# A change to a kernel

A Trainium2 kernel in Tile. Each change is traced through the code before it is run; then its result is given, and at the end why.

## The inputs

From the reference program:

~~~python
D_MODEL = 1024
BATCH = 1
SEQ = 512
DEPTH = 1
D_RNN = D_MODEL
N_LRU_BLOCKS = 16
LRU_BLOCK = D_RNN // N_LRU_BLOCKS
CONV_WIDTH = 4
LRU_C = 8.0
N_HEADS = 16
HEAD_DIM = 64
N_KV_GROUPS = 4
HEADS_PER_GROUP = N_HEADS // N_KV_GROUPS
D_ATTN = N_HEADS * HEAD_DIM
D_KV = N_KV_GROUPS * HEAD_DIM
CMP_LEN = 32
CMP_STRIDE = 16
CMP_HIDDEN = 256
SEL_LEN = 64
SEL_TOPK = 16
WINDOW = 512
Q_BLOCK = 64
FORCE_SCORE = 1e4
R_SEL = SEL_LEN // CMP_STRIDE
R_CMP = CMP_LEN // CMP_STRIDE
ALIBI_MAX_BIAS = 8.0
D_FF = 2816
D_PLE = 256
NORM_EPS = 1e-6
_IN_SIZES = (D_RNN, D_RNN, D_ATTN, D_KV, D_KV, D_KV, D_KV, D_KV, D_KV, 3 * N_HEADS, D_MODEL, D_MODEL)
D_IN = sum(_IN_SIZES)
IN_SPLITS = tuple(int(c) for c in np.cumsum(_IN_SIZES)[:-1])
DEPTH_2 = 2
CTX_LEN = 256
GRID_W = 64
N_HEADS_2 = 8
N_KV_HEADS = 2
GQA = N_HEADS_2 // N_KV_HEADS
ATTN_WIDTH = N_HEADS_2 * HEAD_DIM
KV_WIDTH = N_KV_HEADS * HEAD_DIM
WINDOW_2 = 128
ATTN_BLOCK = 128
ATTN_SCALE = HEAD_DIM ** -0.5
CHUNK = 128
def setup_inputs(seed=0):
    out = dict(first_inputs(seed))
    for name, value in second_inputs(seed + 1).items():
        if name != "x":
            out[name + "_2"] = value
    return out
def setup_inputs(seed=0):
    import zlib
    import numpy as np
    out = dict(_drawn_inputs(seed))
    spreads = {}
    factors = {'lru_ba': 7.438,
     'lru_bx': 5.674,
     'cmp_pos_k': 26.358,
     'cmp_pos_v': 3.229,
     'ple_b_gate': 23.205,
     'attn_sink_2': 46.497,
     'gm_bs_2': 23.555,
     'b_rg_2': 5.25,
     'b_re_2': 15.719,
     'ctx_2': 3.009}
    for name, (base, spread) in spreads.items():
        noise = np.random.default_rng([zlib.crc32(name.encode()), seed]).standard_normal(out[name].shape)
        drawn = base * np.exp(spread * noise) if base else spread * noise
        out[name] = jnp.asarray(drawn.astype(out[name].dtype))
    for name, factor in factors.items():
        out[name] = (out[name] * factor).astype(out[name].dtype)
    return out
~~~

## The kernel

This version passes the check below. Parts that the changes do not touch are left out, as marked.

~~~python
import functools
import math
import types
from contextlib import ExitStack
from itertools import chain
import numpy as np
import concourse.bass as bass
import concourse.tile as tile
from concourse import mybir
from concourse.bass import ds
F32 = mybir.dt.float32
F32R = mybir.dt.float32r
# ... lines 13 to 16 left out
OP = mybir.AluOpType
AX = mybir.AxisListType
PSUM = bass.MemoryType.PSUM
S, D, T4 = 512, 1024, 4
# ... lines 21 to 28 left out
def constants():
# ... lines 30 to 44 left out
    cos, sin = np.cos(ang).astype(np.float32), np.sin(ang).astype(np.float32)
    c["cos"] = np.stack([cos, cos], -2).reshape(128, 4, 64)
    c["sin"] = np.stack([-sin, sin], -2).reshape(128, 4, 64)
    j = np.arange(384)[None, :]
    c["band"] = np.where((j >= p) & (j <= p + 256), 0.0, BIG).astype(np.float32)
# ... lines 50 to 61 left out
class Stream:
# ... lines 63 to 65 left out
    def raw(self, c):
        if c < len(self.aps) and c not in self.raws:
            self.raws[c] = self.k.wload(self.aps[c], 8, 256)
    def half(self, c, h):
        if c < self.nsplit and (c, h) not in self.done:
            k = self.k
            self.raw(c)
# ... lines 73 to 81 left out
    def take(self, c, h):
        c += self.base
        self.raw(c + 1)
# ... lines 85 to 88 left out
class Kern:
# ... lines 90 to 94 left out
    def nm(self, s):
        self.n += 1
        return f"{s}_{self.n}"
# ... lines 98 to 100 left out
    def rsqrt(self, pool, v, scale, eps):
        nc = self.nc
        n = v.shape[-1]
        w = pool.tile([128, n], F32, name=self.nm("rq"), tag="rq", bufs=2)
        nc.vector.tensor_scalar(w, v, scale, eps, op0=OP.mult, op1=OP.add)
        s = pool.tile([128, n], I32, name=self.nm("rs"), tag="rs", bufs=2)
        nc.vector.tensor_scalar(s, w.bitcast(I32), 1, None, op0=OP.logical_shift_right)
        y = pool.tile([128, n], F32, name=self.nm("ry"), tag="ry", bufs=4)
        nc.vector.tensor_scalar(y.bitcast(I32), s, -1.0, float(0x5F3759DF), op0=OP.mult, op1=OP.add)
        t = pool.tile([128, n], F32, name=self.nm("rt"), tag="rt", bufs=2)
        c = 1.0
        for _ in range(3):
            if n == 1:
                nc.vector.scalar_tensor_tensor(t, y, w, y, op0=OP.mult, op1=OP.mult)
            else:
                nc.vector.tensor_tensor(t, y, w, op=OP.mult)
                nc.vector.tensor_tensor(t, t, y, op=OP.mult)
            nc.vector.scalar_tensor_tensor(y, t, -3.0 * c * c, y, op0=OP.add, op1=OP.mult)
            c = -2.0 * c ** 3
        nc.vector.tensor_scalar(y, y, 1.0 / c, None, op0=OP.mult)
        return y
# ... lines 122 to 127 left out
    def split(self, hi, lo, src):
        self.nc.scalar.activation(hi, src, AF.Copy)
        self.nc.vector.tensor_tensor(lo, src, hi.bitcast(F32), op=OP.subtract)
    def wload(self, ap, kt, cols):
        raw = self.wraw.tile([128, kt, cols], F32, name=self.nm("wr"), tag="wr")
        d = self.nc.sync.dma_start(raw, ap.rearrange("(k p) c -> p k c", p=128))
# ... lines 134 to 136 left out
        return raw
    def wchunk(self, ap, kt, cols, pool=None, raw=None):
        raw = self.wload(ap, kt, cols) if raw is None else raw
# ... lines 140 to 142 left out
        for k in range(0, kt, step):
            hi = pool.tile([128, step, cols], F32R, name=self.nm("wh"), tag="wh")
            lo = pool.tile([128, step, cols], F32R, name=self.nm("wl"), tag="wl")
            self.split(hi, lo, raw[:, k:k + step, :])
            out += [(hi[:, q, :], lo[:, q, :]) for q in range(step)]
        return out
    def run(self):
        nc, tc, a = self.nc, self.tc, self.a
        with ExitStack() as st:
# ... lines 152 to 155 left out
            self.small = st.enter_context(tc.tile_pool(name="small", bufs=2))
# ... lines 157 to 160 left out
            self.dram = st.enter_context(tc.tile_pool(name="dram", bufs=1, space=bass.MemoryType.DRAM))
            self.modd = [self.dram.tile([2, 6 * D], F32, name=f"modd{l}") for l in range(2)]
            self.first_block()
            self.second_block()
    def open_split(self):
        self.wsps = ExitStack()
        self.wsp = self.wsps.enter_context(self.tc.tile_pool(name="wsp", bufs=3, side="right"))
    def open_psum(self):
        self.pps = ExitStack()
        self.pp = self.pps.enter_context(self.tc.tile_pool(name="pp", bufs=3, space=PSUM))
# ... lines 171 to 181 left out
        r.src, r.dst, r.p2, r.p = {64: v[0], 32: v[2]}, {64: v[1], 32: v[3]}, v[4], v[5]
# ... lines 183 to 188 left out
    def open_work(self):
        tc = self.tc
        w = self.wst = ExitStack()
        self.wraw = w.enter_context(tc.tile_pool(name="wraw", bufs=2))
        self.wsp = w.enter_context(tc.tile_pool(name="wsp", bufs=3))
        self.open_psum()
    VECS2 = [("c_2", 8), ("c_ctx_2", 8), ("conv_w_2", 12), ("gm_bs_2", 8), ("ln2_g_2", 8), ("ln2_b_2", 8),
# ... lines 196 to 198 left out
    def vectors(self, z, engine):
        nc, a = self.nc, self.a
        for vecs in ((self.VECS, self.VECS2)[z],):
# ... lines 202 to 204 left out
            for name, n in vecs:
                src = a[name]
                src = bass.AP(tensor=src.tensor, offset=src.offset, ap=[[128, n], [1, 128]])
# ... lines 208 to 213 left out
    def norm_hT(self, pool, x, gain, hi, lo, work):
        nc = self.nc
        ss = self.small.tile([128, 4], F32, name=self.nm("ss"), tag="ss")
# ... lines 217 to 221 left out
        r = self.rsqrt(self.small, ss, 1.0 / D, 1e-6)
        for i, t in enumerate(xn):
            nc.vector.tensor_scalar(t, x[:, i, :], r[:, i:i + 1], None, op0=OP.mult)
        for j in range(8):
# ... lines 226 to 229 left out
            nc.vector.scalar_tensor_tensor(lo[:, j, :], pt, gain[:, j:j + 1], hi[:, j, :].bitcast(F32),
                                           op0=OP.mult, op1=OP.subtract)
    def first_block(self):
        nc, tc, a = self.nc, self.tc, self.a
        with ExitStack() as st:
# ... lines 235 to 239 left out
            xb = self.st.enter_context(tc.tile_pool(name="xb", bufs=1, side="right"))
# ... lines 241 to 243 left out
        self.rt = self.st.enter_context(tc.tile_pool(name="rt", bufs=1, side="right"))
        self.route_constants(self.rt)
        self.wraw = self.st.enter_context(tc.tile_pool(name="wraw", bufs=2, side="right"))
# ... lines 247 to 251 left out
    def proj(self, w, N=512):
        hh, hl = self.hT
        ps = [self.pp.tile([128, N], F32, name=self.nm("pj"), tag="pp") for _ in range(w[0][0].shape[-1] // 128)]
        for k0 in range(0, 8, 4):
            for m, p_ in enumerate(ps):
# ... lines 257 to 261 left out
    def projg(self, W, c, N):
        hh, hl = self.hT
        ps = [self.pp.tile([128, N], F32, name=self.nm("pj"), tag="pp") for _ in range(2)]
        for h in range(2):
            w = W.take(c, h)
# ... lines 267 to 273 left out
    def fill(self):
        if self.bg is not None:
            next(self.bg, None)
# ... lines 277 to 284 left out
    def mixer(self):
        nc, tc, a = self.nc, self.tc, self.a
        with ExitStack() as st:
            hp = st.enter_context(tc.tile_pool(name="hp", bufs=1))
            hh = hp.tile([128, 8, 512], F32R, name="hh")
            hl = hp.tile([128, 8, 512], F32R, name="hl")
            with tc.tile_pool(name="xp", bufs=1) as xp:
# ... lines 292 to 311 left out
            gwp = gws.enter_context(tc.tile_pool(name="gwp", bufs=1, side="right"))
            for br in ("sl", "w"):
                n = 304 if br == "sl" else 256
                if n > 256:
                    raw = gwp.tile([128, 8, n], F32, name="vgw")
                    for o, c in (("v" + br, slice(0, 256)), ("g", slice(256, n))):
                        src = a["w_in"][:, OFF[o]:OFF[o] + c.stop - c.start]
                        nc.sync.dma_start(raw[:, :, c], src.rearrange("(k p) c -> p k c", p=128))
                    hi = gwp.tile([128, 8, n], F32R, name="vgh")
                    lo = gwp.tile([128, 8, n], F32R, name="vgl")
                    for k in range(0, 8, 4):
                        self.split(hi[:, k:k + 4], lo[:, k:k + 4], raw[:, k:k + 4])
# ... lines 324 to 337 left out
            wk = self.wk = st.enter_context(tc.tile_pool(name="awork", bufs=2))
# ... lines 339 to 342 left out
            for c in range(4):
# ... lines 344 to 347 left out
                for m, ps in enumerate(self.proj(w)):
                    Q = []
                    for s in range(2):
# ... lines 351 to 353 left out
                        nc.vector.scalar_tensor_tensor(q[64:128], src, 0.125, q[0:64].bitcast(F32),
                                                       op0=OP.mult, op1=OP.subtract)
# ... lines 356 to 358 left out
    def keys(self, m):
        nc = self.nc
        KD = {}
        for br in ("sl", "w"):
            (ps,) = self.proj(self.win("k" + br, 128 * m, 128))
            for s in range(2):
# ... lines 365 to 370 left out
                nc.vector.tensor_tensor(kl[0:64], src, own, op=OP.subtract)
                nc.vector.tensor_tensor(kl[64:128], src, own, op=OP.subtract)
                KD[br, 2 * m + s] = (kh, kl)
        return KD
    def compress(self, kp):
# ... lines 376 to 378 left out
        with tc.tile_pool(name="cmp", bufs=1) as cp, tc.tile_pool(name="cpp", bufs=2, space=PSUM) as cpp:
            w1, w2, E = {}, {}, {}
            for kv in ("k", "v"):
# ... lines 382 to 390 left out
                for m, ps in enumerate(self.proj(w)):
# ... lines 392 to 399 left out
            G = {}
            for kv in ("k", "v"):
                ps = cpp.tile([128, 256], F32, name="hp" + kv, tag="hp")
# ... lines 403 to 408 left out
                G[kv] = xs
            for kv in ("k", "v"):
                ps = cpp.tile([128, 2, 128], F32, name="ht" + kv, tag="hp")
                for t in range(2):
                    nc.tensor.transpose(ps[:, t, :], G[kv][:, t * 128:(t + 1) * 128], self.ident)
                hid = cp.tile([128, 2, 128], F32, name="hid" + kv)
                nc.vector.tensor_copy(hid, ps)
                if kv == "k":
                    ps = cpp.tile([64, 128], F32, name="kcp", tag="hp")
# ... lines 418 to 423 left out
                    for s in range(2):
                        nc.vector.scalar_tensor_tensor(kl[s * 64:(s + 1) * 64], ps, 0.5, kh[0:64].bitcast(F32),
                                                       op0=OP.mult, op1=OP.subtract)
                else:
                    ps = cpp.tile([64, 4, 64], F32, name="vcp", tag="hp")
# ... lines 429 to 445 left out
    def pair(self, t, Q, KD):
# ... lines 447 to 464 left out
        nc.vector.tensor_tensor(pc, pc, m8[:, :, :, None].to_broadcast([128, 2, 4, 32]), op=OP.subtract)
# ... lines 466 to 484 left out
        for bi, br in enumerate(("sl", "w")):
            kh, kl = KD[br, g]
            PT = []
            for s in range(2):
                h = 2 * t + s
                B = wk.tile([128, 512], F32, name=self.nm("B"), tag="B")
                nc.gpsimd.tensor_scalar(B, dm, SLOPE[h], None, op0=OP.mult)
                pt_ = wk.tile([128, 4, 512], F32, name=self.nm("PT"), tag="PT", bufs=2)
                for i in range(4):
# ... lines 494 to 501 left out
                    nc.vector.tensor_tensor_reduce(P[:, :n], sc[:, :n], B[:, 384 - 128 * i:512], -1.0, 3.0e38,
# ... lines 503 to 526 left out
    def rnn_vectors(self):
# ... lines 528 to 545 left out
        for _ in range(4):
# ... lines 547 to 567 left out
    def rnn(self, c, yA):
# ... lines 569 to 571 left out
        H, X, G = [], [], []
# ... lines 573 to 585 left out
        for m in range(2):
# ... lines 587 to 589 left out
            G.append(g)
        for m in range(2):
# ... lines 592 to 612 left out
            nc.vector.tensor_mul(h, h, G[m])
# ... lines 614 to 627 left out
    def row(self, pool, name, ap, n=D, engine=None):
        t = pool.tile([128, n], F32, name=self.nm(name), tag=name)
        (engine or self.nc.scalar).dma_start(t, bass.AP(tensor=ap.tensor, offset=ap.offset, ap=[[0, 128], [1, n]]))
        return t
    def mix_out(self, xb):
# ... lines 633 to 637 left out
        with tc.tile_pool(name="wo", bufs=8) as wo, tc.tile_pool(name="mo", bufs=2) as mo, \
                tc.tile_pool(name="po", bufs=2, space=PSUM) as po:
# ... lines 640 to 648 left out
    def norm_add(self, x, o, g, pool):
        nc = self.nc
        t = pool.tile([128, 1024], F32, name=self.nm("nt"), tag="nt")
        ss = self.small.tile([128, 1], F32, name=self.nm("ss"), tag="ss1", bufs=4)
        nc.scalar.activation(t, o, AF.Square, accum_out=ss)
        r = self.rsqrt(self.small, ss, 1.0 / D, 1e-6)
        nc.vector.scalar_tensor_tensor(t, o, r, g, op0=OP.mult, op1=OP.mult)
        nc.vector.tensor_tensor(x, x, t, op=OP.add)
    def ffn(self):
# ... lines 658 to 663 left out
        with ExitStack() as st:
# ... lines 665 to 667 left out
            with ExitStack() as s2:
                hp = s2.enter_context(tc.tile_pool(name="hp2", bufs=1))
                hh = hp.tile([128, 8, 512], F32R, name="h2h")
                hl = hp.tile([128, 8, 512], F32R, name="h2l")
                self.hT = (hh, hl)
                with tc.tile_pool(name="fx", bufs=1) as fx:
                    self.norm_hT(None, x, self.v["norm_ffn_pre"], hh, hl, fx)
                fw = s2.enter_context(tc.tile_pool(name="fw", bufs=2))
                with tc.tile_pool(name="fp", bufs=4, space=PSUM) as fp:
                    keep, self.pp = self.pp, fp
                    self.bg = self.modulation(fw, fp, keep)
                    for c in range(NF // 2):
                        pg = self.proj(self.wchunk(chunk(2 * c), 8, 256, raw=raws.get(2 * c)))
                        T = []
# ... lines 682 to 686 left out
                        pu = self.proj(self.wchunk(chunk(2 * c + 1), 8, 256, raw=raws.get(2 * c + 1)))
# ... lines 688 to 690 left out
                    for _ in self.bg:
# ... lines 692 to 696 left out
            plw = self.pls.enter_context(tc.tile_pool(name="plw", bufs=4, side="right"))
# ... lines 698 to 702 left out
            with tc.tile_pool(name="o2", bufs=1) as o2p, tc.tile_pool(name="mo2", bufs=2) as mo, \
                    tc.tile_pool(name="dp", bufs=4, space=PSUM) as dp:
# ... lines 705 to 710 left out
                def add(i, ps):
                    sm = self.small.tile([128, 1], F32, name=self.nm("ss"), tag="ss1", bufs=4)
                    nc.vector.tensor_tensor(sm, ss[:, i, 0:1], ss[:, i, 1:2], op=OP.add)
                    r = self.rsqrt(self.small, sm, 1.0 / D, 1e-6)
                    for n, o in enumerate((o2[:, i], ps)):
# ... lines 716 to 720 left out
                for n in range(2):
                    po = [dp.tile([128, 512], F32, name=self.nm("dn"), tag="dn") for _ in range(4)]
# ... lines 723 to 736 left out
    def ple(self):
        nc, tc, a = self.nc, self.tc, self.a
        x = self.x
        with self.pls, tc.tile_pool(name="plep", bufs=1) as pl, tc.tile_pool(name="plw1", bufs=4) as plw1, \
                tc.tile_pool(name="plg", bufs=4, space=PSUM) as pg:
# ... lines 742 to 746 left out
            H = []
# ... lines 748 to 751 left out
            def turn(i):
                hi, lo = H[i]
                for h in range(2):
# ... lines 755 to 759 left out
                    nc.vector.tensor_tensor(lo[:, ks], ps, hi[:, ks].bitcast(F32), op=OP.subtract)
# ... lines 761 to 776 left out
            T = []
# ... lines 778 to 792 left out
    def modulation(self, pool, pp, pt_pool):
# ... lines 794 to 797 left out
        for r, n in enumerate(("c_2", "c_ctx_2")):
# ... lines 799 to 822 left out
        for l in range(2):
            for s in range(3):
# ... lines 825 to 827 left out
                for j in range(4):
                    o = ba.offset + s * 2048 + j * 512
                    nc.gpsimd.dma_start(modr[32 * j:32 * j + 2], bass.AP(tensor=ba.tensor, offset=o, ap=[[0, 2], [1, 512]]))
# ... lines 831 to 850 left out
    def mrow(self, pool, l, r, n, tag, engine=None):
        return self.row(pool, tag, self.modd[l][r, n * D:(n + 1) * D], D, engine)
    def second_block(self):
# ... lines 854 to 856 left out
        self.ctxd = self.dram.tile([256, D], F32, name="ctxd")
        self.W = None
        for l in range(2):
            self.layer(l)
    def transposeN(self, src, n, j, tag="pp"):
# ... lines 862 to 865 left out
    def affine_split(self, hi, lo, src, sc, sh, pool):
        nc = self.nc
        t = pool.tile([128, src.shape[-1]], F32, name=self.nm("af"), tag="af", bufs=2)
        nc.scalar.activation(t, src, AF.Identity, scale=sc, bias=sh)
        self.split(hi, lo, t)
    def layer(self, l):
        nc, tc, a = self.nc, self.tc, self.a
        NT = 4 if l else 6
        self.hxd = self.dram.tile([NT * 128, D], F32, name=f"hxd{l}")
        self.yd = self.dram.tile([NT * 256, D], F32, name=f"yd{l}")
        if l:
            self.open_split()
            self.open_psum()
        self.lrs = ExitStack()
        with ExitStack() as st:
            self.kvs = ExitStack()
            kv = self.kvs.enter_context(tc.tile_pool(name="kv", bufs=1, side="right"))
            self.open_route(l, NT, self.lrs.enter_context(tc.tile_pool(name="lr", bufs=1)), kv)
            nk = 768
# ... lines 885 to 913 stand in the diff
            else:
                self.project(c)
                c.hs.close()
                cw = c.st.enter_context(tc.tile_pool(name="cw", bufs=1, side="right"))
                c.wg = cw.tile([128, 8, 36], F32, name="wg1"), cw.tile([128, 2, 36], F32, name="c121")
                self.logit_parts(l, 1, *c.wg)
            self.logit_parts(l, 0, *self.wg)
            self.lws.close()
            if l == 0:
                x = self.open_side(l, 0)
                steps = self.side_input(x)
                with tc.tile_pool(name="po2", bufs=4, space=PSUM) as po:
                    self.side_out(c, po, steps)
            for _ in steps:
                pass
            c.st.close()
            sums.close()
            self.project(x)
            x.hs.close()
            self.W.raw(self.W.base + 1)
            self.kvs.close()
            self.wsps.close()
            with tc.tile_pool(name="po2", bufs=4, space=PSUM) as po:
# ... lines 937 to 939 left out
        with tc.tile_pool(name="ep", bufs=1, side="right") as ep:
            with tc.tile_pool(name="es", bufs=1) as es, tc.tile_pool(name="e2", bufs=1, side="right") as e2:
                self.expert_store(l, es, ep, e2)
                self.route(l, NT, es)
                self.experts(l, NT, ep)
            if l == 1:
                with tc.tile_pool(name="fin", bufs=2) as fin:
                    self.finish(fin)
        self.r0s.close()
        self.lrs.close()
        self.prev = self.yd
    def open_route(self, l, NT, pool, kv):
        T = lambda n, *sh, dt=F32: pool.tile([128, *sh], dt, name=f"{n}{l}")
        self.rd = types.SimpleNamespace(dm=T("rdm", NT, 4), ohg=T("rohg", NT, 4), dg=T("rdg", NT, 4), M=T("rM", NT, 32, dt=BF),
                                        OH=[T(f"rOH{k}", NT, 32, dt=BF) for k in range(2)])
        self.lbias = T("lbias", 36)
        for n, c0, c1 in (("b_rg_2", 0, 4), ("b_re_2", 4, 36)):
            src = self.a[n][l]
            self.nc.scalar.dma_start(self.lbias[:, c0:c1], bass.AP(tensor=src.tensor, offset=src.offset, ap=[[0, 128], [1, c1 - c0]]))
        self.wg = T("wg", 8, 36), T("c12", 2, 36)
# ... lines 960 to 966 stand in the diff
        gb, s2 = T("gb", 8, 2), T("s2", 8)
        vec = lambda n: self.v[n][:, 8 * l:8 * l + 8]
        nc.vector.tensor_scalar(s2, self.mcol(l, r, 4), 1.0, None, op0=OP.add)
        for z, n in enumerate(("ln1_g_2", "ln1_b_2")):
            nc.vector.tensor_tensor(gb[:, :, z], vec(n), s2, op=OP.mult)
        nc.vector.tensor_tensor(gb[:, :, 1], gb[:, :, 1], self.mcol(l, r, 3), op=OP.add)
        nc.vector.tensor_tensor(wg, wr, gb[:, :, 0:1].to_broadcast([128, 8, 36]), op=OP.mult)
        ps = self.pp.tile([2, 36], F32, name=self.nm("c12p"), tag="pp")
        for k in range(8):
            nc.tensor.matmul(ps, gb[:, k, :], wr[:, k, :], start=k == 0, stop=k == 7)
        rows = T("c12r", 36)[0:2]
        nc.vector.tensor_copy(rows, ps)
        ps = self.pp.tile([128, 2, 36], F32, name=self.nm("c12p"), tag="pp")
        for z in range(2):
# ... lines 981 to 989 stand in the diff
        c.N = c.NT * 128
        c.place = "right" if r else "left"
        c.st, c.hs = ExitStack(), ExitStack()
        mp = c.st.enter_context(tc.tile_pool(name="mixp", bufs=1, side=c.place))
        if not c.kv_only:
            c.mix = mp.tile([128, 8, c.N], F32R, name="mh"), mp.tile([128, 8, c.N], F32R, name="ml")
        c.x = self.x
        if r:
            c.x = mp.tile([128, 2, 1024], F32, name="cx")
            if l == 0:
                nc.scalar.dma_start(c.x, a["ctx_2"][0].rearrange("(i p) d -> p i d", p=128))
        return c
    def side_input(self, c):
        nc, tc, a = self.nc, self.tc, self.a
        l, r, NT, N, x = c.l, c.r, c.NT, c.N, c.x
        hp = c.hs.enter_context(tc.tile_pool(name="hp2_", bufs=1, side=c.place))
        hh = hp.tile([128, 8, N], F32R, name="lh")
        hl = hp.tile([128, 8, N], F32R, name="ll")
        c.hT = hh, hl
# ... lines 1009 to 1015 stand in the diff
            nc.vector.tensor_tensor(sc1, self.v["ln2_g_2"], sc1, op=OP.mult)
            sh1 = sh_
        with ExitStack() as st:
            afp = st.enter_context(tc.tile_pool(name="afp", bufs=2, side=c.place))
            n = 2 if l else NT
            for i in range(0, NT, n):
                if l:
# ... lines 1023 to 1029 stand in the diff
                    src = self.transposeN(x[:, i:i + n, :], n, j)
# ... lines 1031 to 1045 stand in the diff
    def tokpairs(self, W, c, NT):
        w = W.both(c)
        for i2 in range(NT // 2):
            ps = self.pp.tile([128, 2, 256], F32, name=self.nm("tk"), tag="pp")
            for i1 in range(2):
                self.projtok(ps[:, i1, :], w, 2 * i2 + i1)
            for i1 in range(2):
                yield 2 * i2 + i1, ps[:, i1, :]
    def rope(self, out, src, i, nh, wk):
        nc = self.nc
        t = wk.tile([128, nh * 64], F32, name=self.nm("rp"), tag="g2", bufs=1)
        c = self.cos[:, i, None, :].to_broadcast([128, nh, 64])
        nc.vector.tensor_tensor(out.rearrange("p (h d) -> p h d", d=64), src.rearrange("p (h d) -> p h d", d=64), c, op=OP.mult)
        sv = src.rearrange("p (h b e d) -> p h b e d", b=2, e=2, d=16)
        tv = t.rearrange("p (h b e d) -> p h b e d", b=2, e=2, d=16)
        sn = self.sin[:, i].rearrange("p (b e d) -> p b e d", b=2, e=2)
        for e in range(2):
            nc.vector.tensor_tensor(tv[:, :, :, e], sv[:, :, :, 1 - e],
                                    sn[:, None, :, e].to_broadcast([128, nh, 2, 16]), op=OP.mult)
        nc.vector.tensor_tensor(out, out, t, op=OP.add)
    def project(self, c):
        nc, tc, a, v = self.nc, self.tc, self.a, self.v
# ... lines 1068 to 1075 stand in the diff
        pend = []
        def put(post):
            if len(pend) == 2:
                pend.pop(0)()
            pend.append(post)
        def turned(src, n):
            pt = self.pp.tile([128, n, 128], F32, name=self.nm("tq"), tag="pp")
            for q in range(n):
                nc.tensor.transpose(pt[:, q, :], src[:, q * 128:(q + 1) * 128], self.ident)
            return pt
        def key(i, ps):
            kt = wk.tile([128, 128], F32, name=self.nm("kt"), tag="g1", bufs=4)
            if r == 0:
                self.rope(kt, ps[:, 0:128], i, 2, wk)
            else:
                nc.vector.tensor_copy(kt, ps[:, 0:128])
            nc.scalar.activation(self.V2[:, k0 + i, :], ps[:, 128:256], AF.Copy)
            def post():
                pt = turned(kt, 1)[:, 0, :]
                cs = slice((k0 + i) * 128, (k0 + i + 1) * 128)
                for g in range(2):
# ... lines 1097 to 1101 left out
                    nc.vector.tensor_tensor(kl[0:64, cs], src, own, op=OP.subtract)
                    nc.vector.tensor_tensor(kl[64:128, cs], src, own, op=OP.subtract)
            return post
        def query(i, ps, QS):
# ... lines 1106 to 1110 left out
            def post():
                pt = turned(qt, 2)
                for s in range(2):
# ... lines 1114 to 1116 left out
                    nc.vector.scalar_tensor_tensor(QS[s][64:128, :, i * 128:(i + 1) * 128], src, 0.125,
                                                   hi.bitcast(F32), op0=OP.mult, op1=OP.subtract)
            return post
        for i, ps in self.tokpairs(W, 0, NT):
            put(key(i, ps))
        Q = []
        if not c.kv_only:
            for q in range(2):
                Q.append([hp.tile([128, 2, N], F32R, name=self.nm("Q"), tag=f"Q{s}{q}") for s in range(2)])
                for i, ps in self.tokpairs(W, 1 + q, NT):
                    put(query(i, ps, Q[q]))
            self.bg = chain(self.gm_mix(l, NT, c.mix, hp, wk, W, 3), self.conv_mix(l, NT, c.mix, wk, W, 5))
# ... lines 1129 to 1131 left out
        if not c.kv_only:
            with tc.tile_pool(name="sp2", bufs=2, space=PSUM) as sp, tc.tile_pool(name="op2", bufs=1, space=PSUM) as op_:
                self.attention(Q, NT, r, c.mix, wk, sp, op_)
            for _ in self.bg:
                pass
            self.bg = None
            W.base += 8
# ... lines 1139 to 1185 left out
    def scores(self, h, n, q, NT, r, wk, sp):
# ... lines 1187 to 1191 left out
        nm_ = self.nsink[:, h:h + 1]
        n4 = wk.tile([128, 4], F32, name=self.nm("n4"), tag="n4", bufs=4)
        n1, n2, z, zs = (n4[:, i:i + 1] for i in range(4))
        if nl:
            sc = sp.tile([128, nl], F32, name=self.nm("s2"), tag="sps")
            for i_, kk in enumerate((kh, kl)):
                nc.tensor.matmul(sc, q, kk[:, lo * 128:lo * 128 + nl], start=i_ == 0, stop=i_ == 1)
            b0 = (lo - n + 1) * 128
            nc.vector.tensor_tensor_reduce(P[:, :nl], sc, self.band[:, b0:b0 + nl], -1.0, nm_, OP.add, OP.min, n1)
            nm_ = n1
        sc = sp.tile([128, 256], F32, name=self.nm("s2"), tag="sps")
        for i_, kk in enumerate((kh, kl)):
# ... lines 1204 to 1206 left out
        nc.scalar.activation(zs, self.sink[:, h:h + 1], AF.Exp, bias=n2)
# ... lines 1208 to 1211 left out
    def conv_mix(self, l, NT, mix, wk, W, c0):
# ... lines 1213 to 1215 left out
        for m, ps in enumerate((yield from self.projg(W, c0, N))):
# ... lines 1217 to 1221 left out
        for m, ps in enumerate((yield from self.projg(W, c0 + 1, N))):
# ... lines 1223 to 1229 left out
        for m, ps in enumerate((yield from self.projg(W, c0 + 2, N))):
            nc.vector.tensor_tensor(Y[m], Y[m], ps, op=OP.mult)
            self.split(mix[0][:, 4 + m, :], mix[1][:, 4 + m, :], Y[m])
    def gm_mix(self, l, NT, mix, hp, wk, W, c0):
# ... lines 1234 to 1241 left out
        u = hp.tile([128, NT, 256], F32, name="gmu")
        for i, ps in self.tokpairs(W, c0, NT):
# ... lines 1244 to 1248 left out
        for i, ps in self.tokpairs(W, c0 + 1, NT):
# ... lines 1250 to 1253 left out
            mv = wk.tile([128, 2], F32, name=self.nm("mv"), tag="bmv", bufs=2)
            nc.vector.bn_stats(st, t)
            nc.vector.bn_aggr(mv, st)
            rs = self.rsqrt(self.small, mv[:, 1:2], 1.0, 4e-6)
            nc.vector.tensor_scalar(t, t, mv[:, 0:1], rs, op0=OP.subtract, op1=OP.mult)
            ps = self.pp.tile([128, 256], F32, name=self.nm("gs"), tag="pp")
            for g in range(4):
                nc.tensor.matmul(ps[:, g * 64:(g + 1) * 64], wT[:, g, :], t[:, g * 64:(g + 1) * 64], start=True, stop=True)
            for g in range(4):
                gs = slice(g * 64, (g + 1) * 64)
                nc.vector.scalar_tensor_tensor(u[:, i, gs], ps[:, gs], bs[:, g:g + 1], u[:, i, gs], op0=OP.add, op1=OP.mult)
            yield
        for q in range(2):
            ps = self.transposeN(u, NT, q)
            nc.scalar.activation(mix[0][:, 6 + q, :], ps, AF.Copy, scale=0.5)
            nc.vector.scalar_tensor_tensor(mix[1][:, 6 + q, :], ps, 0.5, mix[0][:, 6 + q, :].bitcast(F32),
                                           op0=OP.mult, op1=OP.subtract)
    def layer_norm(self, x, src, pool):
        nc = self.nc
        st = pool.tile([128, 2, 6], F32, name=self.nm("lst"), tag="lst", bufs=2)
        for h in range(2):
# ... lines 1275 to 1280 stand in the diff
        nc.vector.bn_aggr(mv, st)
        rs = self.rsqrt(self.small, mv[:, 1:2], 1.0, 1e-6)
        nb = pool.tile([128, 1], F32, name=self.nm("lnb"), tag="lnb", bufs=2)
        nc.vector.scalar_tensor_tensor(nb, mv[:, 0:1], -1.0, rs, op0=OP.mult, op1=OP.mult)
        return rs, nb
    def side_out(self, c, po, steps=None):
        nc, tc, a = self.nc, self.tc, self.a
        l, r, NT, x, mix = c.l, c.r, c.NT, c.x, c.mix
        i0 = 4 if r else 0
        st = c.st
        if r == 0:
            self.open_front(l)
            w = []
            for q in range(4):
                self.W.raw(self.W.base + q)
                raw = self.W.raws.pop(self.W.base + q)
                t = self.place16(f"wo{q}", 2, 8, 256, dt=F32R)
                for k in range(0, 8, 4):
                    self.split(t[:, 0, k:k + 4], t[:, 1, k:k + 4], raw[:, k:k + 4])
                w.append([(t[:, 0, k], t[:, 1, k]) for k in range(8)])
            self.W = None
        rw = st.enter_context(tc.tile_pool(name="rows", bufs=1, side=c.place))
        so = st.enter_context(tc.tile_pool(name="so", bufs=2, side=c.place))
        nst = 2 if r else 4
        def row(n):
            src = a[n][l]
            if r:
                return self.row(rw, n, src, D, nc.sync)
            t = so.tile([128, 1024], F32, name=n, tag="st", bufs=nst)
            nc.sync.dma_start(t, bass.AP(tensor=src.tensor, offset=src.offset, ap=[[0, 128], [1, D]]))
# ... lines 1311 to 1313 left out
        B = row("ln1_b_2")
        C2 = self.mrow(rw, l, r, 3, "C2r", nc.sync)
        G = row("ln1_g_2")
        t = so.tile([128, 1024], F32, name="c2t", tag="st", bufs=nst) if r else B
        nc.gpsimd.tensor_scalar(A2, A2, 1.0, None, op0=OP.add)
        nc.gpsimd.tensor_tensor(t, A2, B, op=OP.mult)
        nc.gpsimd.tensor_tensor(C2, C2, t, op=OP.add)
        nc.gpsimd.tensor_tensor(A2, A2, G, op=OP.mult)
# ... lines 1322 to 1327 left out
        def begin():
            t = so.tile([128, 1024], F32, name=self.nm("st"), tag="st", bufs=nst)
            return t, so.tile([128, 2, 6], F32, name=self.nm("lst"), tag="lst", bufs=NT)
        def half(i, h, o, tile):
            t, st = tile
            hs = slice(h * 512, (h + 1) * 512)
            nc.vector.tensor_tensor(t[:, hs], o, g1[:, hs], op=OP.mult)
            nc.vector.scalar_tensor_tensor(t[:, hs], x[:, i, hs], ALPHA, t[:, hs], op0=OP.mult, op1=OP.add)
            nc.vector.bn_stats(st[:, h], t[:, hs])
        def inputs(i, t, sc):
# ... lines 1338 to 1344 left out
            if r:
                nc.gpsimd.tensor_tensor(x[:, i, :], x[:, i, :], G, op=OP.mult)
                nc.gpsimd.tensor_tensor(x[:, i, :], x[:, i, :], B, op=OP.add)
# ... lines 1348 to 1362 left out
        def part(i, h, t, sc):
            halves = logits(t, h, wg)
            next(halves)
# ... lines 1366 to 1381 left out
        def follow():
            late[:] = [z for z in late if next(z, self) is None]
            for z in new:
                next(z)
            late.extend(new)
            new.clear()
            if steps:
                next(steps, None)
# ... lines 1390 to 1392 left out
        for q, i in units:
# ... lines 1394 to 1397 left out
            prod(O[i], i, q, self.W.both(q) if r else w[q])
# ... lines 1399 to 1410 left out
            new.append(part(i, h, tiles[i][0], sc))
# ... lines 1412 to 1415 left out
        if r:
            self.W.base += 4
    def pick(self, i0, i1, le, pool):
# ... lines 1419 to 1421 left out
        T = lambda name, *sh: pool.tile([128, n, *sh], F32, name=self.nm(name), tag=name, bufs=1)
# ... lines 1423 to 1433 left out
        for k in range(2):
# ... lines 1435 to 1438 left out
            nc.vector.tensor_tensor(dd, v, b8(m[k]), op=OP.subtract)
            if k == 0:
                nc.vector.tensor_tensor(dg, g, b4(gm), op=OP.subtract)
# ... lines 1442 to 1458 left out
        nc.vector.tensor_tensor(d.dm[:, ti], m[1], m[0], op=OP.subtract)
    def route(self, l, NT, ep):
# ... lines 1461 to 1473 left out
        with ExitStack() as st:
            wk = st.enter_context(tc.tile_pool(name="rk", bufs=1))
            rp = st.enter_context(tc.tile_pool(name="rps", bufs=1, space=PSUM))
            T = lambda n, *sh, dt=F32, p=128: wk.tile([p, *sh], dt, name=n)
# ... lines 1478 to 1600 left out
    def open_front(self, l):
        self.r0s = ExitStack()
        self.rp = self.r0s.enter_context(self.tc.tile_pool(name="r0", bufs=1, side="right"))
        self.R13 = [[self.rp.tile([128, 4, 2, 512], F32, name=f"r130{i}") for i in range(2)]]
        self.r16 = self.r0s.enter_context(self.tc.tile_pool(name="r16", bufs=4, side="right"))
        self.g2 = [self.rp.tile([128, D * BLOCK[l] // 128], F32, name=f"g2s{r}") for r in range(2 - l)]
    def load_front(self, l):
        nc, g2 = self.nc, self.g2
        self.R2 = [[self.wraw.tile([128, 2, 1024], F32, name=f"r20{i}", tag="wr") for i in range(2)]]
# ... lines 1610 to 1612 left out
        CX = D // ng
        for r, t in enumerate(g2):
            for z in range(ng):
                src = self.modd[l][r, 5 * D + z * CX:5 * D + (z + 1) * CX]
                nc.sync.dma_start(t[z * BLOCK[l]:(z + 1) * BLOCK[l]], bass.AP(tensor=src.tensor, offset=src.offset, ap=[[0, BLOCK[l]], [1, CX]]))
        if l == 0:
            nc.gpsimd.tensor_tensor(g2[1], g2[1], g2[0], op=OP.subtract)
# ... lines 1620 to 1633 left out
    def expert_store(self, l, es, ep, e2):
# ... lines 1635 to 1640 left out
        self.xg = [ep.tile([128, D // ng], F32, name=f"xg{i}") for i in range(2 * ng)]
# ... lines 1642 to 1649 left out
        src = src.rearrange("o p f -> p (o f)")
# ... lines 1651 to 1656 left out
    def experts(self, l, NT, ep):
# ... lines 1658 to 1664 left out
        with ExitStack() as st:
# ... lines 1666 to 1668 left out
            py = st.enter_context(tc.tile_pool(name="py", bufs=2, space=PSUM))
# ... lines 1670 to 1672 left out
            yd = self.yd.rearrange("t (h c) -> (t h) c", h=ng)
            def gather(i, tokc):
                pin(nc.gpsimd.indirect_dma_start(xg[i % XG], None, hx, bass.IndirectOffsetOnAxis(tokc.bitcast(U32), 0),
# ... lines 1676 to 1685 left out
            def first(H, X, s, n):
# ... lines 1687 to 1707 left out
            def scatter(Y, dstc, gate, isc):
# ... lines 1709 to 1714 left out
                d = nc.gpsimd.indirect_dma_start(yd, bass.IndirectOffsetOnAxis(dstc.bitcast(U32), 0), ys, None,
                                                 bounds_check=NT * 256 * ng - 1, oob_is_err=False)
                for e in out:
                    tc.declare_no_dep(d.ins, e.ins, reason="rows of other slots")
# ... lines 1719 to 1728 left out
            def place(i):
                return 0 if i % 2 == 0 else 1 + i // 2 % 2
            def ld(i, n):
# ... lines 1732 to 1737 left out
                self.expert_load(l, place(i), n, e, new > 0)
# ... lines 1739 to 1742 left out
            rows = [(n, i) for n, i in (("ln1_g_2", l), ("ln1_b_2", l), ("ln2_g_2", 1), ("ln2_b_2", 1))][:2 + 2 * l]
            self.rows = [self.row(ep, n, a[n][i], D, nc.sync) for n, i in rows]
            for i, n in ((0, 0), (0, 1), (0, 2), (0, 3), (1, 0), (1, 1), (1, 2), (1, 3), (3, 0), (3, 1), (3, 2), (3, 3)):
                ld(i, n)
            X = {0: turn(xg[0], nx, "xT")}
            H, Y, A = {}, {}, {}
            for i, n in order:
# ... lines 1750 to 1755 left out
                if n < 2:
                    first(H[i], X[i], place(i), n)
                else:
                    second(Y[i], A[i], place(i), n - 2)
# ... lines 1760 to 1774 left out
            if l == 0:
                self.W = self.stream(1)
                self.W.raw(0)
                self.W.raw(1)
            more = nc.values_load(self.cnt[:, 0:1], min_val=0, max_val=self.NI - NS)
            with tc.For_i(0, more, 1) as iv:
                ev = ep.tile([1, 1], I32, name="ev")
                nc.vector.tensor_copy(ev, self.eid[:, ds(iv + NS, 1)])
                tk = ep.tile([128, 2], I32, name="tk")
                nc.vector.tensor_copy(tk[:, 0:1], self.tok[:, ds(iv + NS, 1)])
                nc.vector.tensor_copy(tk[:, 1:2], self.dst[:, ds(iv + NS, 1)])
                tg = ep.tile([128, 2], F32, name="tg")
                nc.vector.tensor_copy(tg[:, 0:1], self.gate[:, ds(iv + NS, 1)])
                if l == 0:
                    nc.vector.tensor_copy(tg[:, 1:2], self.isc[:, ds(iv + NS, 1)])
                e = nc.sync.value_load(ev, min_val=0, max_val=31)
                gather(0, tk[:, 0:1])
                for n in range(4):
                    self.expert_load(l, 0, n, ds(e, 1))
                xx = turn(xg[0], nx, "xT")
                hh = bank(ph, "ph")
                for n in range(2):
                    first(hh, xx, 0, n)
                aa = turn(silu(hh), na, "aT")
                yy = bank(py, "py")
                for n in range(2):
                    second(yy, aa, 0, n)
# ... lines 1802 to 1809 stand in the diff
                hs = slice(h * 512, (h + 1) * 512)
                for k, (w, t) in enumerate(((self.aident, x), (self.ident, y[:, 0]), (self.ident, y[:, 1]))):
                    nc.tensor.matmul(ps[:, hs], w, t[:, hs], start=k == 0, stop=k == 2)
            return ps
        t = y[:, 0, :]
        (nc.gpsimd if by == "POOL" else nc.vector).tensor_tensor(t, t, y[:, 1, :], op=OP.add)
        nc.vector.scalar_tensor_tensor(t, x, ALPHA, t, op0=OP.mult, op1=OP.add)
        return t
    def open_sums(self, st, pool):
        self.aident = pool.tile([128, 128], F32, name=self.nm("aid"), tag="aid", bufs=1)
        self.nc.vector.tensor_scalar(self.aident, self.ident, ALPHA, None, op0=OP.mult)
        return st.enter_context(self.tc.tile_pool(name="fsp", bufs=2, space=PSUM))
    def moe_norm(self, x, i, pool, pp, by):
# ... lines 1823 to 1829 stand in the diff
            for i, by in enumerate(("DVE", "PE", "POOL", "PE")):
                x = self.x[:, i, :]
                out = a["out"][i * 128:(i + 1) * 128, :]
                if i < 3:
                    self.moe_norm(x, i, pool, pp, by)
                    (nc.vector if i else nc.gpsimd).tensor_tensor(x, x, G, op=OP.mult)
                    nc.gpsimd.tensor_tensor(x, x, B, op=OP.add)
                    nc.sync.dma_start(out, x)
                    continue
                t = self.moe_sum(x, i, pool, pp, by)
                st6 = pool.tile([128, 2, 6], F32, name=self.nm("lst"), tag="lst", bufs=2)
                for h in range(2):
                    nc.vector.bn_stats(st6[:, h], t[:, h * 512:(h + 1) * 512])
                mv = pool.tile([128, 2], F32, name=self.nm("lmv"), tag="lmv", bufs=2)
                nc.vector.bn_aggr(mv, st6)
                rs = self.rsqrt(self.small, mv[:, 1:2], 1.0, 1e-6)
                for h in range(2):
                    hs = slice(h * 512, (h + 1) * 512)
                    nc.vector.scalar_tensor_tensor(x[:, hs], t[:, hs], mv[:, 0:1], G[:, hs], op0=OP.subtract, op1=OP.mult)
                    nc.vector.scalar_tensor_tensor(x[:, hs], x[:, hs], rs, B[:, hs], op0=OP.mult, op1=OP.add)
                    (nc.scalar if h else nc.sync).dma_start(out[:, hs], x[:, hs])
# ... lines 1851 to 1854 left out
def kernel(**inputs):
# ... lines 1856 to 1871 left out
    a["out"] = nc.dram_tensor("out", (S, D), F32, kind="ExternalOutput").ap()
# ... lines 1873 to 1877 left out
    return np.asarray(res.results[0]["out"]).reshape(1, S, D)
~~~

## The check

Each version is built for the chip and then run in the instruction-level simulator with its race detector on. The run must end, and the outputs must be finite and agree with the reference within bounds. A version can fail by a data race, a semaphore race, a deadlock, NaN or inf, wrong values, a read of memory that it has not written, or a refusal by the build. The simulator fills memory that was never written with NaN and refuses most reads of bytes that still belong to an earlier tile. Tile gives a tile its slot at its first write; tiles of one tag take their slots in the order in which the code first writes them, while other ready work may be reordered; a deadlock over slots is found when the kernel is built.

## Change 1, to the kernel above

~~~diff
--- before.py
+++ after.py
@@ -885,29 +885,47 @@
             self.K2 = [(kv.tile([128, nk], F32R, name=f"k2h{g}"), kv.tile([128, nk], F32R, name=f"k2l{g}")) for g in range(2)]
             self.V2 = kv.tile([128, 6, 128], F32, name="v2")
             self.sink = kv.tile([128, 8], F32, name="sink")
-            sk = a["attn_sink_2"][l]
-            nc.scalar.dma_start(self.sink, bass.AP(tensor=sk.tensor, offset=sk.offset, ap=[[0, 128], [1, 8]]))
             self.nsink = kv.tile([128, 8], F32, name="nsink")
-            nc.vector.tensor_scalar(self.nsink, self.sink, -1.0, None, op0=OP.mult)
             self.band = kv.tile([128, 384], F32, name="band")
-            nc.scalar.dma_start(self.band, a["c_band"])
             self.cos = kv.tile([128, 4, 64], F32, name="cos")
-            nc.scalar.dma_start(self.cos, a["c_cos"])
             self.sin = kv.tile([128, 4, 64], F32, name="sin")
-            nc.scalar.dma_start(self.sin, a["c_sin"])
+            def tables(queue):
+                sk = a["attn_sink_2"][l]
+                self.router_weights(l, self.wr0, queue)
+                for t, n in ((self.cos, "c_cos"), (self.sin, "c_sin"), (self.band, "c_band")):
+                    queue.dma_start(t, a[n])
+                queue.dma_start(self.sink, bass.AP(tensor=sk.tensor, offset=sk.offset, ap=[[0, 128], [1, 8]]))
+                nc.vector.tensor_scalar(self.nsink, self.sink, -1.0, None, op0=OP.mult)
+            if l == 0:
+                tables(nc.scalar)
             self.zero = kv.tile([128, 1], F32, name="zero")
             nc.gpsimd.memset(self.zero, 0.0)
             sums = ExitStack()
             if l:
                 self.fyp = sums.enter_context(tc.tile_pool(name="fyp", bufs=2, side="right"))
+                self.gb = self.fyp.tile([128, 2, 1024], F32, name="gb", tag="gb", bufs=1)
+                self.fyb = 3
                 self.fsp = self.open_sums(sums, self.fyp)
             c = self.open_side(l, 1)
-            for _ in self.side_input(c):
+            steps = self.side_input(c)
+            if l:
+                next(steps)
+                with tc.issue_after(self.part):
+                    self.W = self.stream(l)
+                    self.W.raw(0)
+            for _ in steps:
                 pass
             if l:
                 x = self.open_side(l, 0)
                 steps = self.side_input(x)
-                next(steps)
+                first = self.part
+                with tc.issue_after(first):
+                    for z, n in enumerate(("ln2_g_2", "ln2_b_2")):
+                        src = a[n][0]
+                        nc.sync.dma_start(self.gb[:, z], bass.AP(tensor=src.tensor, offset=src.offset, ap=[[0, 128], [1, D]]))
+                    next(steps)
+                    self.W.raw(1)
+                    tables(nc.sync)
                 self.project(c)
                 c.hs.close()
                 c.wg = None
@@ -960,7 +978,6 @@
         self.lws = ExitStack()
         self.lwp = kv if l else self.lws.enter_context(self.tc.tile_pool(name="lw", bufs=1))
         self.wr0 = self.lwp.tile([128, 8, 36], F32, name="wr0")
-        self.router_weights(l, self.wr0)
     def logit_parts(self, l, r, wg, c12):
         nc, wr = self.nc, self.wr0
         T = lambda n, *sh: self.lwp.tile([128, *sh], F32, name=self.nm(n))
@@ -981,9 +998,9 @@
             nc.tensor.matmul(ps[:, z], self.ident[0:2, z:z + 1].to_broadcast([2, 128]), rows, start=True, stop=True)
         nc.vector.tensor_copy(c12[:, 0], ps[:, 0])
         nc.vector.tensor_tensor(c12[:, 1], ps[:, 1], self.lbias, op=OP.add)
-    def router_weights(self, l, wr):
+    def router_weights(self, l, wr, queue):
         for n, c0, c1 in (("w_rg_2", 0, 4), ("w_re_2", 4, 36)):
-            self.nc.scalar.dma_start(wr[:, :, c0:c1], self.a[n][l].rearrange("(k p) c -> p k c", p=128))
+            queue.dma_start(wr[:, :, c0:c1], self.a[n][l].rearrange("(k p) c -> p k c", p=128))
     def open_side(self, l, r):
         nc, tc, a = self.nc, self.tc, self.a
         c = types.SimpleNamespace(l=l, r=r, NT=2 if r else 4, kv_only=l == 1 and r == 1)
@@ -1009,7 +1026,7 @@
         sc1 = hp.tile([128, 8], F32, name="sc1")
         nc.vector.tensor_scalar(sc1, self.mcol(l, r, 1), 1.0, None, op0=OP.add)
         sh1 = self.mcol(l, r, 0)
-        if l:
+        if l and r:
             sh_ = hp.tile([128, 8], F32, name="sh1")
             nc.vector.tensor_tensor(sh_, self.v["ln2_b_2"], sc1, op=OP.mult)
             nc.vector.tensor_tensor(sh_, sh_, sh1, op=OP.add)
@@ -1023,7 +1040,11 @@
                     for q in range(i, i + n):
                         if r:
                             nc.sync.dma_start(x[:, q, :], self.ctxd[q * 128:(q + 1) * 128, :])
-                        self.moe_norm(x[:, q, :], q + 4 * r, self.fyp, self.fsp, ("PE", "DVE", "PE", "POOL")[q] if r == 0 else ("POOL", "PE")[q])
+                        if r:
+                            self.moe_norm(x[:, q, :], q + 4, self.fyp, self.fsp, ("DVE", "PE")[q])
+                        else:
+                            t = self.moe_sum(x[:, q, :], q, self.fyp, self.fsp, ("PE", "DVE", "PE", "PE")[q])
+                            self.gained_norm(x[:, q, :], t, self.gb, self.fyp)
                     yield
                 ts = slice(i * 128, (i + n) * 128)
                 for j in range(8):
@@ -1031,15 +1052,6 @@
                     self.affine_split(hh[:, j, ts], hl[:, j, ts], src, sc1[:, j:j + 1], sh1[:, j:j + 1], afp)
                     if l == 0:
                         yield
-            if l and r == 0:
-                gb = self.fyp.tile([128, 2, 1024], F32, name="gb", tag="fy", bufs=4)
-                for z, n in enumerate(("ln2_g_2", "ln2_b_2")):
-                    src = a[n][0]
-                    nc.scalar.dma_start(gb[:, z], bass.AP(tensor=src.tensor, offset=src.offset, ap=[[0, 128], [1, D]]))
-                G, B = gb[:, 0], gb[:, 1]
-                for q in range(NT):
-                    nc.gpsimd.tensor_tensor(x[:, q, :], x[:, q, :], G, op=OP.mult)
-                    nc.gpsimd.tensor_tensor(x[:, q, :], x[:, q, :], B, op=OP.add)
     def stream(self, l):
         cols = lambda w, os: [self.a[w][l, :, o * 256:(o + 1) * 256] for o in os]
         return Stream(self, (cols("w_in_2", (2, 0, 1, 6, 7, 4, 5, 3)) + cols("w_out_2", range(4))) * (2 - l), 4)
@@ -1068,8 +1080,8 @@
         l, r, NT, N = c.l, c.r, c.NT, c.N
         self.hT = c.hT
         k0 = 0 if r == 0 else 4
+        hp = c.hs.enter_context(tc.tile_pool(name="h2", bufs=1, side=c.place))
         wk = c.hs.enter_context(tc.tile_pool(name="l2w", bufs=2, side=c.place))
-        hp = c.hs.enter_context(tc.tile_pool(name="h2", bufs=1, side=c.place))
         if self.W is None:
             self.W = self.stream(l)
         W = self.W
@@ -1275,6 +1287,16 @@
             nc.vector.bn_stats(st[:, h], src[:, h * 512:(h + 1) * 512])
         rs, nb = self.ln_scale(st, pool)
         nc.scalar.activation(x, src, AF.Identity, scale=rs, bias=nb)
+    def gained_norm(self, x, src, gb, pool):
+        nc = self.nc
+        st = pool.tile([128, 2, 6], F32, name=self.nm("lst"), tag="lst", bufs=2)
+        for h in range(2):
+            nc.vector.bn_stats(st[:, h], src[:, h * 512:(h + 1) * 512])
+        mv = pool.tile([128, 2], F32, name=self.nm("lmv"), tag="lmv", bufs=2)
+        nc.vector.bn_aggr(mv, st)
+        rs = self.rsqrt(self.small, mv[:, 1:2], 1.0, 1e-6)
+        nc.vector.scalar_tensor_tensor(x, src, mv[:, 0:1], gb[:, 0], op0=OP.subtract, op1=OP.mult)
+        nc.vector.scalar_tensor_tensor(x, x, rs, gb[:, 1], op0=OP.mult, op1=OP.add)
     def ln_scale(self, st, pool):
         nc = self.nc
         mv = pool.tile([128, 2], F32, name=self.nm("lmv"), tag="lmv", bufs=2)
@@ -1802,8 +1824,8 @@
                 scatter(yy, tk[:, 1:2], tg[:, 0:1], tg[:, 1:2])
     def moe_sum(self, x, i, pool, pp, by):
         nc = self.nc
-        y = pool.tile([128, 2, 1024], F32, name=self.nm("fy"), tag="fy", bufs=4)
-        nc.sync.dma_start(y, self.prev[i * 256:(i + 1) * 256, :].rearrange("(p k) d -> p k d", k=2))
+        y = pool.tile([128, 2, 1024], F32, name=self.nm("fy"), tag="fy", bufs=self.fyb)
+        self.part = nc.sync.dma_start(y, self.prev[i * 256:(i + 1) * 256, :].rearrange("(p k) d -> p k d", k=2)).ins
         if by == "PE":
             ps = pp.tile([128, 1024], F32, name=self.nm("fs"), tag="fs")
             for h in range(2):
@@ -1823,7 +1845,7 @@
         self.layer_norm(x, self.moe_sum(x, i, pool, pp, by), pool)
     def finish(self, pool):
         nc, a = self.nc, self.a
-        self.prev = self.yd
+        self.prev, self.fyb = self.yd, 4
         G, B = self.rows[2:]
         with ExitStack() as st:
             pp = self.open_sums(st, pool)
~~~

### Trace

1. The diff, hunk by hunk.
- `layer`: the sink, band, cos, sin and router-weight loads move into `tables(queue)`, called on `nc.scalar` for l=0 and on `nc.sync` for l=1. `self.gb` (tag `gb`, bufs 1) and `self.fyb = 3` are new. The weight stream is made early, and two `issue_after` blocks are added.
- `open_route` loses its `router_weights` call, and `router_weights` gains `queue`.
- `side_input`: the gain fold is kept only for `l and r`. Side 0 uses `moe_sum` plus `gained_norm`, and the later gpsimd gain block goes.
- `project`: pools `h2` and `l2w` swap order.
- `gained_norm` is new. `moe_sum` uses `bufs=self.fyb` and keeps `self.part`. `finish` sets `fyb` to 4.

2. Does every table get its bytes before its first read? For l=0, `tables(nc.scalar)` runs directly after the `kv` tiles are made, and `self.wr0` already exists from `open_route`. `logit_parts(l, 1, ...)` comes after `project(c)`, so `wr0`, cos, sin, band and sink are written earlier in program order. For l=1, `tables(nc.sync)` precedes `self.project(c)`. The context side has r=1 and is `kv_only`, so it runs no rope and no attention. `self.logit_parts(l, 0, *self.wg)` comes later still. `nsink` is computed after the `sink` DMA in the same function, and Tile tracks that read-after-write. `lbias` keeps its own scalar DMA. The names are written before use on both layers.

3. Is `self.part` defined at each use? `steps = self.side_input(c)` is a generator. For l=1, r=1, NT=2 and n=2, so the first `next(steps)` runs q=0 and q=1 and stops at `yield`. `moe_sum` was then called with rows 4 and 5, so `self.part` is the y DMA of row 5. The second generator has not started when `first = self.part` is read, so `first` is that same DMA. Both blocks therefore point backwards: gb loads, y loads of rows 0 and 1, `raw(1)` and tables all follow an older sync DMA. By itself, an edge to an earlier instruction makes no cycle. `.ins` on a DMA handle is a form already used at `d.ins`.

4. Can the three `fy` slots jam the sync queue? First writes are rows 4, 5, 0, 1, 2, 3. Rows 4, 5 and 0 take the three slots. Row 1 waits until one of them is free; row 4's is free after its reads: its vector add and `scalar_tensor_tensor`, then `layer_norm`, since `by` is "DVE" and `t = y[:, 0, :]`. Those need `x` of the context, whose ctxd DMA is written before the y DMA of row 4, and nothing issued after row 1. Rows 2 and 3 wait in the same way, each until one of the three slots is free. Row 0 is normalised with `gb`, whose two DMAs are written before `next(steps)` and need only an empty slot. No later load is awaited by an earlier one.

5. Does the early stream lose its data or its slots? `experts` for l=0 already does `self.W = self.stream(1)` with `raw(0)` and `raw(1)`. Layer 1 now replaces it with a fresh `Stream`, so chunk 0 is loaded again. The old two `wr` tiles are written and never read, so their releases depend only on their own DMAs. With bufs 2 the new chunk 0 takes the first old slot and new chunk 1 the second. `project` finds `self.W` not None and takes chunk 0 from the new object. The result is a redundant load of the same weights, not stale data. Lines 134 to 136 of `wload` are left out, so what else it records is not visible.

6. Are the values the same? The old form was h = xhat·(g·(1+s)) + (b·(1+s)+shift). The new side 0 stores x = xhat·g + b before the transposes, then applies sc1 = 1+s and sh1 = shift, which is equal. The old residual became xhat·g + b through the removed gpsimd block, so the later residual agrees. The context keeps `layer_norm` without gain and keeps the fold under `if l and r`. Its own x is not mixed afterwards, because it is `kv_only`. Inside `gained_norm`, (src − mean)·G, then ·rs + B, is the same normalisation with the same 1e-6.

7. Are `gained_norm` operands legal? For "PE" rows `src` is the [128,1024] PSUM sum. The Trainium skill's PSUM page allows a VectorE instruction at most one tensor input from PSUM, pointer scalars aside. In the first `scalar_tensor_tensor` only `src` is in PSUM; `gb[:, 0]` and `mv` are in SBUF, and the output x is SBUF. The second reads x and `gb[:, 1]`, both SBUF and both starting at partition 0, so the different-quadrant hazard of the Vector page is absent. Each `bn_stats` takes 512 elements, one bank. Overwriting x follows PE's read of x, a tracked write-after-read.

8. Are space and PSUM unchanged? Before, `fy` held 4 × 8 KiB = 32 KiB. Now it holds 3 × 8 KiB plus `gb` 8 KiB, again 32 KiB. `lst`, `lmv` and `aid` keep their shapes. PSUM: `fs` is 2 × 2 banks and `pp` 3 banks, 7 of 8; row 3 moving from POOL to PE reuses the two `fs` slots. `po2` opens for l=1 after `sums.close()`.

9. Does the pool swap break stack order? `h2` and `l2w` both enter `c.hs` on one side and close together in reverse order, with total size unchanged. `kv` is opened before `sums` and closed after it, as earlier.

10. Does `finish` still work? `self.prev, self.fyb = self.yd, 4` is set before any `moe_sum` there. Layer 0 never calls `moe_sum`, so the missing attribute is never read in that layer.

11. Does removing the gpsimd block drop an order? It wrote x after the transposes; those waits go with it. Now x is finished by VectorE before `transposeN` reads it, and the transposes depend on that tracked write. `for _ in steps` finishes rows 2 and 3 before `sums.close()`.

12. Weighing: no step reached a failure. The riskiest new access is the in-place gained write of x before the transposes, fed by `gb`. It is closed by the gb DMAs standing before `next(steps)` and by the unfolded `sc1` for side 0. The remaining doubt is in the unseen lines of `wload` beside the replaced stream. The forecast is a pass.

Verdict before the run: it passes the check (chance of passing: 83 in 100).

### Result

The version passed the check. It also gave the right result on a Trainium2 chip.

## Why change 1 passed

A near version read memory that it had not written, or went out of bounds:

~~~text
RuntimeError: Attempt to read data for sbuf tensor gb_16906 (id: 2027) accessed memory that's potentially conflicting with
  - r132_2365_13368 (line 1643, 
~~~

From that version to this one:

~~~diff
--- before.py
+++ after.py
@@ -921,9 +921,9 @@
                 first = self.part
                 with tc.issue_after(first):
-                    next(steps)
-                    self.W.raw(1)
                     for z, n in enumerate(("ln2_g_2", "ln2_b_2")):
                         src = a[n][0]
                         nc.sync.dma_start(self.gb[:, z], bass.AP(tensor=src.tensor, offset=src.offset, ap=[[0, 128], [1, D]]))
+                    next(steps)
+                    self.W.raw(1)
                     tables(nc.sync)
                 self.project(c)
~~~

The easiest place to break is the order of three statements inside `with tc.issue_after(first):`. `next(steps)` runs side 0 up to its first `yield`, so it traces `self.gained_norm(x[:, q, :], t, self.gb, self.fyp)` for rows 0 and 1. Each call reads `gb[:, 0]` as the gain and `gb[:, 1]` as the bias. What keeps it right is that the loop with `nc.sync.dma_start(self.gb[:, z], ...)`, for z = 0 and 1, stands above `next(steps)`. Both halves have a writer on record, and Tile makes the reads wait for those DMAs.

The near version differs only here: it has `next(steps)` and `self.W.raw(1)` above the loop. Rows 0 and 1 then read `gb` before any statement has written it, and Tile can order a read only after a write already traced. The message names the read tensor, `gb_16906`, and says the bytes potentially conflict with `r132_2365_13368`, an earlier tile. The exact reading instruction is not named; likely it is the first `scalar_tensor_tensor` of row 0, which takes `gb[:, 0]`. The deciding rule comes from the code's order together with the check's stated refusal of bytes that still belong to an earlier tile. The Trainium skill is not needed for it.

The near version on a chip: not run.

The trace in hindsight. Step 4 decided the case, with its remark that the two `gb` DMAs "are written before `next(steps)`", and step 12 names that as one of the two things that close the riskiest access. Step 4 used the fact for a deadlock question; the near version shows it guards against an unwritten read.

The counts hold on recount: three `fy` slots for rows 4, 5, 0; 3 × 8 KiB + 8 KiB = 32 KiB against 4 × 8 KiB before; 4 + 3 = 7 PSUM banks. Step 5 rested partly on left-out lines of `wload`. The pass settles that doubt for this build, and the correct chip run settles the values of the in-place gained write.

To carry over. When a parameter load moves from a late block to feed a generator's body, check that the statement loading it stands above the first `next()` that reaches the reader, since the body is traced at that call and not where the generator is made.
